# A change to a kernel

A Trainium2 kernel in Tile for eight cores. Each change is traced through the code before it is run; then its result is given, and at the end why.

## The inputs

From the reference program:

~~~python
D_MODEL = 2048
BATCH = 1
SEQ = 2048
DEPTH = 1
D_MIX = D_MODEL
W_POOL = D_MIX // 2
W_LRU = D_MIX - W_POOL
POOL_WINDOWS = (2, 4, 8, 16)
N_POOL_GROUPS = len(POOL_WINDOWS)
POOL_GROUP = W_POOL // N_POOL_GROUPS
N_LRU_HEADS = 4
LRU_HEAD = W_LRU // N_LRU_HEADS
N_DIR = 2
CONV_WIDTH = 4
LRU_C = 8.0
EPS = 1e-6
kernel_name = "bidir_hybrid_pool_rglru_block"
_first_inputs = setup_float32
_narrow_inputs = setup_float32
~~~

The reference program's inputs, by name, type and shape, before any split over the cores:

~~~text
x: bfloat16 [1, 2048, 2048]
c: bfloat16 [1, 2048]
norm_g: bfloat16 [1, 2048]
w_ada: bfloat16 [1, 2048, 6144]
b_ada: bfloat16 [1, 6144]
w_in: bfloat16 [1, 2048, 4096]
b_in: bfloat16 [1, 4096]
w_pool: bfloat16 [1, 4, 256, 256]
b_pool: bfloat16 [1, 4, 256]
pool_scale: bfloat16 [1, 1024]
conv_w: bfloat16 [1, 4, 1024]
conv_b: bfloat16 [1, 1024]
w_gate: bfloat16 [1, 2, 4, 256, 512]
b_gate: bfloat16 [1, 2, 4, 512]
lru_lambda: bfloat16 [1, 2, 1024]
out_norm_pool_g: bfloat16 [1, 1024]
out_norm_lru_g: bfloat16 [1, 1024]
w_out: bfloat16 [1, 2048, 2048]
b_out: bfloat16 [1, 2048]
final_norm_g: bfloat16 [2048]
~~~

## The kernel

This version passes the check below.

~~~python
import numpy as np
import ml_dtypes
from concourse import mybir, bass
from concourse.replica_groups import get_dma_mask_from_physical, logical_to_physical_core_id
from concourse.libnrt import PhysicalAddress
Q = ("core_b", "hbm")
AF = mybir.ActivationFunctionType
ALU = mybir.AluOpType
AX = mybir.AxisListType
BF = mybir.dt.bfloat16
F32 = mybir.dt.float32
NB = 416
LAG = 2
def input_shard_spec():
    return {
        "w_out": (None, None, Q),
        "b_out": (None, Q),
        "final_norm_g": (Q,),
        "conv_w": (None, None, Q),
        "conv_b": (None, Q),
        "w_pool": (None, Q, None, None),
        "b_pool": (None, Q, None),
        "pool_scale": (None, Q),
        "w_gate": (None, None, Q, None, None),
        "b_gate": (None, None, Q, None),
        "lru_lambda": (None, None, Q),
        "out_norm_pool_g": (None, Q),
        "out_norm_lru_g": (None, Q),
    }
def band_tables():
    S = 2048
    tab = np.zeros((8, 128, NB), np.float32)
    for pid in range(8):
        th, q = pid // 4, pid % 4
        w = (2, 4, 8, 16)[q]
        lo, hi = w // 2, w - w // 2 - 1
        def coef(s, t):
            a, b = max(t - lo, 0), min(t + hi, S - 1)
            v = 1.0 / (b - a + 1) if a <= s <= b else 0.0
            return v - (1.0 if s == t else 0.0)
        base = th * 1024
        for slot, j in ((0, 0), (1, 3), (2, 7)):
            for d in range(128):
                t = base + j * 128 + d
                for s in range(max(0, d - 16), min(128, d + 17)):
                    tab[pid, s, slot * 128 + d] = coef(base + j * 128 + s, t)
        for d in range(8):
            t = base + 3 * 128 + d
            for s in range(112, 128):
                tab[pid, s, 384 + d] = coef(base + 2 * 128 + s, t)
            t = base + 3 * 128 + 120 + d
            for s in range(16):
                tab[pid, s, 392 + d] = coef(base + 4 * 128 + s, t)
        if th == 1:
            for d in range(8):
                for s in range(8):
                    tab[pid, s, 400 + d] = coef(base - 8 + s, base + d)
        else:
            for d in range(8):
                for s in range(8):
                    tab[pid, 8 + s, 408 + d] = coef(base + 1024 + s, base + 1016 + d)
    return tab.astype(ml_dtypes.bfloat16)
def mask_tables():
    m = np.zeros((8, 128, 34), np.float32)
    for pid in range(8):
        th, q = pid // 4, pid % 4
        m[pid, :, 0] = 1.0 if th == 1 else 0.0
        m[pid, :, 1] = 1.0 if th == 0 else 0.0
        part = (1 - th) * 4 + q
        v = np.zeros((8, 4), np.float32)
        if th == 1:
            v[part, 0:2] = 1.0
        else:
            v[part, 2:4] = 1.0
        m[pid, :, 2:] = v.reshape(-1)[None, :]
    return m
def kernel(tc, ins, outs):
    nc = tc.nc
    V, A, P, T, S = nc.vector, nc.scalar, nc.gpsimd, nc.tensor, nc.sync
    G8 = [list(range(8))]
    out = outs[0]
    x, w_in, w_ada = ins["x"], ins["w_in"], ins["w_ada"]
    ident_d = nc.inline_tensor(np.eye(128, dtype=ml_dtypes.bfloat16), name="ident_d")
    band_d = nc.inline_tensor(band_tables(), name="band_d")
    mask_d = nc.inline_tensor(mask_tables(), name="mask_d")
    pS = S.partition_id()
    thS, qS = pS // 4, pS & 3
    pP = P.partition_id()
    qP = pP & 3
    pV = V.partition_id()
    thV = pV // 4
    with tc.sbuf_pool(name="main", bufs=1) as mp, tc.psum_pool(name="psum", bufs=8) as pp:
        used = [0]
        def at(name, shape, dt, off=None):
            n = int(np.prod(shape[1:])) * (4 if dt == F32 else 2)
            if off is None:
                off = used[0]
                used[0] = off + (n + 31) // 32 * 32
            return mp.tile(shape, dt, name=name, offset=off)
        def psum(shape=(128, 512), dt=F32):
            return pp.tile(list(shape), dt, name="ps", tag="ps")
        big = at("big", [128, 16448], F32)
        RECV = big[:].rearrange("p (j r f) -> p j r f", j=8, r=8)
        hT = big[:, 0:8192].bitcast(BF).rearrange("p (k t) -> p k t", k=16)
        w_ul = big[:, 8192:10240].bitcast(BF).rearrange("p (k t) -> p k t", k=16)
        w_up = big[:, 10240:12288].bitcast(BF).rearrange("p (k t) -> p k t", k=16)
        w_g = big[:, 12288:16384].bitcast(BF).rearrange("p (k t) -> p k t", k=16)
        a_all = big[:, 8192:12288].rearrange("p (k t) -> p k t", k=4)
        B0 = used[0]
        xt = [at("x%d" % j, [128, 2048], BF) for j in range(8)]
        trs = [at("tr%d" % j, [128, 1024], F32, off=B0 + j * 4096) for j in range(2)]
        tis = [at("ti%d" % j, [128, 1024], BF, off=B0 + 8192 + j * 2048) for j in range(2)]
        a2s = [at("a2%d" % j, [128, 1024], BF, off=B0 + 12288 + j * 2048) for j in range(2)]
        tns = [at("tn%d" % j, [128, 1024], BF, off=B0 + 16384 + j * 2048) for j in range(2)]
        used[0] = B0
        YP = [at("YP%d" % h, [128, 4, 516], F32) for h in range(2)]
        YL = [at("YL%d" % h, [128, 4, 516], F32) for h in range(2)]
        C0 = used[0]
        wada_s = at("wada_s", [128, 16, 512], BF)
        wada_g = at("wada_g", [128, 16, 512], BF, off=C0)
        bx = at("bx", [128, 4, 1024], BF, off=C0)
        vv = at("vv", [128, 4, 1024], BF, off=C0 + 8192)
        hh = at("hh", [128, 4, 1024], BF)
        D0 = used[0]
        w_o = at("w_o", [128, 16, 512], BF)
        xs = [at("xs%d" % j, [128, 2048], BF, off=D0 + j * 4096) for j in range(2)]
        sqj = at("sqj", [128, 2048], BF, off=D0 + 8192)
        xh = at("xh", [16, 2048], BF, off=D0 + 12288)
        wgate = at("wgate", [128, 2, 2, 512], BF)
        wpool = at("wpool", [128, 2, 256], BF)
        ident = at("ident", [128, 128], BF)
        ones = at("ones", [128, 128], BF)
        band = at("band", [128, NB], BF)
        mask = at("mask", [128, 34], F32)
        Vc = at("Vc", [16, 128], BF)
        V1 = at("V1", [68, 128], BF)
        cT = at("cT", [128, 16], F32)
        V2 = at("V2", [36, 128], BF)
        v1T = at("v1T", [128, 68], F32)
        v2T = at("v2T", [128, 36], F32)
        th_c = at("th_c", [128, 16], F32)
        cact = at("cact", [128, 16], BF)
        modl = at("modl", [128, 4], F32)
        MOD = at("MOD", [128, 8, 4], F32)
        gs = at("gs", [128, 16], F32)
        shc = at("shc", [128, 16], BF)
        car = at("car", [128, 2], F32)
        CAR = at("CAR", [128, 8, 2], F32)
        epst = at("epst", [128, 1], F32)
        hv = at("hv", [128, 36], F32)
        bU = at("bU", [128, 2], F32)
        bG = at("bG", [128, 4], F32)
        hG = at("hG", [128, 4], F32)
        kk = at("kk", [128, 24], F32)
        ssx = [at("ssx%d" % j, [128, 1], F32) for j in range(9)]
        rx = [at("rx%d" % j, [128, 1], F32) for j in range(9)]
        mh = at("mh", [128, 16], F32)
        rr = [at("rr%d" % j, [128, 4], F32) for j in range(4)]
        rq = [at("rq%d" % j, [128, 4], F32) for j in range(4)]
        gcol = at("gcol", [128, 4], F32)
        ghi = at("ghi", [128, 4], BF)
        glo = at("glo", [128, 4], F32)
        gate_bc = at("gate_bc", [128, 512], F32)
        gb_bc = at("gb_bc", [128, 512], F32)
        fg_bc = at("fg_bc", [128, 512], BF)
        bo_bc = at("bo_bc", [128, 512], BF)
        hTh = at("hTh", [128, 16, 16], BF)
        U0 = used[0]
        ulru = at("ulru", [128, 2, 1032], BF)
        uc = at("uc", [128, 2, 1024], BF)
        upool = at("upool", [128, 8, 256], BF)
        y2p = at("y2p", [128, 2, 1024], BF, off=used[0] - 4096)
        uhalo = at("uhalo", [16, 256], BF)
        uht = at("uht", [128, 2, 16], BF)
        pooled = at("pooled", [128, 2, 1024], BF)
        yl = at("yl", [128, 2, 1024], BF, off=used[0] - 4096)
        yp = at("yp", [128, 2, 1024], BF)
        y2l = at("y2l", [128, 2, 1024], BF, off=used[0] - 4096)
        payP = [at("payP%d" % h, [128, 516], F32) for h in range(2)]
        payL = [at("payL%d" % h, [128, 516], F32) for h in range(2)]
        zts = [at("zt%d" % h, [128, 512], BF) for h in range(3)]
        yzs = [at("yz%d" % h, [128, 512], BF) for h in range(3)]
        caccs = [at("cacc%d" % h, [128, 512], F32) for h in range(2)]
        dg = at("dg", [128, 8, 128], BF)
        O0 = U0
        t1s = [at("t1_%d" % i, [128, 512], F32, off=O0 + i * 2048) for i in range(2)]
        xbs = [at("xb_%d" % i, [128, 512], F32, off=O0 + 4096 + i * 2048) for i in range(2)]
        xos = [at("xo_%d" % i, [128, 512], BF, off=O0 + 8192 + i * 1024) for i in range(2)]
        pays = [at("po_%d" % i, [128, 257], F32, off=O0 + 8192 + 2048 + i * 1056) for i in range(2)]
        sjunk = at("sjunk", [128, 512], BF, off=O0 + 8192 + 2048 + 2112)
        fss = at("fss", [128, 32], F32)
        E = mybir.EngineType
        order = tc.manual_schedule(engines={E.PE, E.DVE, E.Activation, E.Pool, E.SP})
        order.__enter__()
        rows = lambda ap: ap.rearrange("(k p) -> k p", p=128)
        def ld_win(dst, c0, off, halves=2):
            for h in range(halves):
                k = 16 // halves
                S.dma_start(
                    out=dst[:, h * k:(h + 1) * k, c0:c0 + 256],
                    in_=w_in[0, h * k * 128:(h + 1) * k * 128, bass.ds(qS * 256 + off, 256)].rearrange("(k p) n -> p k n", p=128),
                )
        def ld_x(j):
            S.dma_start(out=xt[j][:], in_=x[0, bass.ds(thS * 1024 + j * 128, 128), :])
        A.dma_start(out=Vc[:], in_=rows(ins["c"][0]))
        A.dma_start(out=ident[:], in_=ident_d[:, :])
        A.dma_start(out=V1[0:16, :], in_=rows(ins["norm_g"][0]))
        A.dma_start(out=V1[16:64, :], in_=rows(ins["b_ada"][0]))
        A.dma_start(out=V1[64:68, :], in_=ins["lru_lambda"][0].rearrange("n (k p) -> (n k) p", p=128))
        ld_x(0)
        ld_x(1)
        for s in range(2):
            S.dma_start(
                out=wada_s[:, :, s * 256:(s + 1) * 256],
                in_=w_ada[0, :, bass.ds(pS * 256 + s * 2048, 256)].rearrange("(k p) n -> p k n", p=128),
            )
        P.dma_start(out=mask[:], in_=mask_d[bass.ds(pP, 1)].rearrange("o p n -> p (o n)"))
        P.dma_start(out=V2[20:28, :], in_=ins["b_gate"][0, :, 0].rearrange("n (k p) -> (n k) p", p=128))
        P.dma_start(out=V2[28:32, :], in_=rows(ins["b_ada"][0, bass.ds(qP * 512 + 4096, 512)]))
        P.dma_start(out=V2[6:8, :], in_=rows(ins["b_pool"][0, 0]))
        P.dma_start(out=V2[8:10, :], in_=rows(ins["pool_scale"][0]))
        P.dma_start(out=V2[32:34, :], in_=rows(ins["out_norm_pool_g"][0]))
        P.dma_start(out=V2[34:36, :], in_=rows(ins["out_norm_lru_g"][0]))
        P.dma_start(out=band[:], in_=band_d[bass.ds(pP, 1)].rearrange("o p n -> p (o n)"))
        ld_win(w_ul, 0, 1024)
        S.dma_start(out=V2[12:20, :], in_=ins["conv_w"][0].rearrange("t (k p) -> (t k) p", p=128))
        S.dma_start(out=V2[10:12, :], in_=rows(ins["conv_b"][0]))
        for i in range(3):
            S.dma_start(out=V2[2 * i:2 * i + 2, :], in_=rows(ins["b_in"][0, bass.ds(qS * 256 + 1024 * (i + 1), 256)]))
        ld_x(2)
        V.memset(mh[:], -0.5)
        V.memset(epst[:], 1e-6)
        V.memset(big[:, 16384:16448], 0.0)
        V.memset(ones[:], 1.0)
        def stat(j, src, rows, vec=False):
            if vec:
                V.scalar_tensor_tensor(out=sqj[0:rows, :], in0=src, scalar=1.0, in1=src, op0=ALU.mult, op1=ALU.mult, accum_out=ssx[j][0:rows, :])
            else:
                A.activation(sqj[0:rows, :], src, AF.Square, accum_out=ssx[j][0:rows, :])
        def stat2(j, rows):
            V.tensor_scalar(ssx[j][0:rows, :], ssx[j][0:rows, :], 1.0 / 2048, 1e-6, op0=ALU.mult, op1=ALU.add)
            P.tensor_tensor(rx[j][0:rows, :], ssx[j][0:rows, :], mh[0:rows, 0:1], op=ALU.pow)
        def pre(j):
            V.tensor_scalar(xs[j % 2][:], xt[j][:], rx[j][:], None, op0=ALU.mult)
        def x_T(ch, K4):
            pt = psum((128, 4, 256), BF)
            for jj in range(2):
                for k in range(4):
                    K = K4 * 4 + k
                    T.transpose(pt[:, k, jj * 128:(jj + 1) * 128], xs[jj][:, K * 128:(K + 1) * 128], ident[:])
            o = hT[:, K4 * 4:K4 * 4 + 4, ch * 256:(ch + 1) * 256]
            if K4 % 2 == 1:
                A.activation(o, pt[:], AF.Copy)
            else:
                V.tensor_copy(o, pt[:])
        def x_chunk(ch):
            for K4 in range(4):
                x_T(ch, K4)
        def u_lru_cols(src, c0, n):
            pu = psum()
            for m in range(2):
                for K in range(16):
                    T.matmul(pu[:, m * n:(m + 1) * n], lhsT=w_ul[:, K, m * 128:(m + 1) * 128], rhs=src[:, K, c0:c0 + n], start=(K == 0), stop=(K == 15))
            return pu
        def u_pool(j, ev=True):
            pu = psum()
            for jj in range(2):
                for K in range(16):
                    T.matmul(pu[:, jj * 256:(jj + 1) * 256], lhsT=hT[:, K, (j + jj) * 128:(j + jj + 1) * 128], rhs=w_up[:, K, :], start=(K == 0), stop=(K == 15))
            if ev:
                A.activation(upool[:, j:j + 2, :].rearrange("p j c -> p (j c)"), pu[:], AF.Copy)
            return pu
        def conv(a, b):
            for m in range(2):
                ct = caccs[m][:, 0:b - a]
                V.tensor_scalar(ct, ulru[:, m, a:b], hv[:, 12 + m:13 + m], hv[:, 10 + m:11 + m], op0=ALU.mult, op1=ALU.add)
                for k in range(1, 4):
                    V.scalar_tensor_tensor(out=(uc[:, m, a:b] if k == 3 else ct), in0=ulru[:, m, a + k:b + k], scalar=hv[:, 12 + k * 2 + m:13 + k * 2 + m], in1=ct, op0=ALU.mult, op1=ALU.add)
        ps = psum()
        T.matmul(ps[:, 0:16], lhsT=Vc[:], rhs=ident[0:16, 0:16], start=True, stop=True)
        V.tensor_copy(cT[:], ps[:, 0:16])
        A.activation(th_c[:], cT[:], AF.Tanh, scale=0.5)
        V.tensor_scalar(th_c[:], th_c[:], 0.5, 0.5, op0=ALU.mult, op1=ALU.add)
        V.tensor_tensor(cact[:], th_c[:], cT[:], op=ALU.mult)
        stat(0, xt[0][:], 128)
        stat(1, xt[1][:], 128, vec=True)
        stat2(0, 128)
        pre(0)
        stat2(1, 128)
        pre(1)
        x_chunk(0)
        ps = psum()
        T.matmul(ps[:, 0:68], lhsT=V1[:], rhs=ident[0:68, 0:68], start=True, stop=True)
        V.tensor_copy(v1T[:], ps[:, 0:68])
        lam = v1T[:, 64:68]
        V.tensor_scalar(kk[:, 0:4], lam, -1.0, None, op0=ALU.mult)
        V.tensor_tensor(kk[:, 4:8], lam, kk[:, 0:4], op=ALU.max)
        A.activation(kk[:, 8:12], kk[:, 4:8], AF.Exp, scale=-1.0)
        A.activation(kk[:, 8:12], kk[:, 8:12], AF.Ln, bias=1.0)
        V.tensor_scalar(kk[:, 0:4], kk[:, 0:4], 0.0, None, op0=ALU.max)
        V.tensor_tensor(kk[:, 8:12], kk[:, 8:12], kk[:, 0:4], op=ALU.add)
        V.tensor_scalar(kk[:, 12:16], kk[:, 8:12], -4.0, None, op0=ALU.mult)
        V.tensor_scalar(kk[:, 20:24], kk[:, 8:12], 4.0, None, op0=ALU.mult)
        psm = psum()
        for j in range(4):
            for K in range(16):
                T.matmul(psm[:, j:j + 1], lhsT=wada_s[:, K, j * 128:(j + 1) * 128], rhs=cact[:, K:K + 1], start=(K == 0), stop=(K == 15))
        V.tensor_copy(modl[:], psm[:, 0:4])
        V.tensor_copy(xt[3][:, 0:4], modl[:])
        with tc.collective(replica_groups=G8, shared_outs=[MOD[:]], sems=1) as cc:
            n = cc.remote_dma_broadcast_einops(MOD[:], modl[:], remote_sem=cc.sems[0], repeat="R p f -> S p R f")
            cc.wait_inc(cc.sems[0], n, acquire=[MOD[:]])
        ld_x(3)
        ld_win(w_up, 0, 0)
        S.dma_start(out=xh[0:8, :], in_=x[0, bass.ds(thS * 1016, 8), :])
        S.dma_start(out=xh[8:16, :], in_=x[0, bass.ds(thS * 1016 + 1024, 8), :])
        ld_x(4)
        ld_x(5)
        ld_x(6)
        ld_x(7)
        for h in range(2):
            S.dma_start(
                out=wada_g[:, h * 8:(h + 1) * 8, :],
                in_=w_ada[0, h * 1024:(h + 1) * 1024, bass.ds(qS * 512 + 4096, 512)].rearrange("(k p) n -> p k n", p=128),
            )
        S.dma_start(out=wgate[:, 0], in_=ins["w_gate"][0, 0, 0].rearrange("(k p) e -> p k e", p=128))
        S.dma_start(out=wgate[:, 1], in_=ins["w_gate"][0, 1, 0].rearrange("(k p) e -> p k e", p=128))
        S.dma_start(out=wpool[:], in_=ins["w_pool"][0, 0].rearrange("(k p) e -> p k e", p=128))
        ld_win(w_g, 0, 2048)
        ld_win(w_g, 256, 3072)
        S.dma_start(out=fg_bc[:], in_=ins["final_norm_g"][:].partition_broadcast(128))
        S.dma_start(out=bo_bc[:], in_=ins["b_out"][0].partition_broadcast(128))
        ps = psum()
        T.matmul(ps[:, 0:36], lhsT=V2[:], rhs=ident[0:36, 0:36], start=True, stop=True)
        r2 = lambda ap: ap.rearrange("p (r i) -> p r i", i=2)
        V.tensor_tensor(r2(gs[:]), MOD[:, :, 2:4], r2(v1T[:, 32:48]), op=ALU.add)
        V.tensor_tensor(r2(shc[:]), MOD[:, :, 0:2], r2(v1T[:, 16:32]), op=ALU.add)
        V.scalar_tensor_tensor(out=gs[:], in0=gs[:], scalar=1.0, in1=v1T[:, 0:16], op0=ALU.add, op1=ALU.mult)
        psb = psum()
        for m in range(2):
            for K in range(16):
                T.matmul(psb[:, m:m + 1], lhsT=w_ul[:, K, m * 128:(m + 1) * 128], rhs=shc[:, K:K + 1], start=(K == 0), stop=(K == 15))
        for K in range(10):
            V.tensor_scalar(w_ul[:, K, :], w_ul[:, K, :], gs[:, K:K + 1], None, op0=ALU.mult)
        for K in range(10, 16):
            A.activation(w_ul[:, K, :], w_ul[:, K, :], AF.Copy, scale=gs[:, K:K + 1])
        stat(2, xt[2][:], 128)
        stat(3, xt[3][:], 128)
        V.tensor_copy(v2T[:], ps[:, 0:36])
        V.tensor_scalar(hv[:], v2T[:], 0.5, None, op0=ALU.mult)
        V.tensor_tensor(bU[:], psb[:, 0:2], v2T[:, 0:2], op=ALU.add)
        def u_ev(pu, ch):
            for m in range(2):
                o = ulru[:, m, 2 + ch * 256: 2 + (ch + 1) * 256]
                if m == 0:
                    V.tensor_scalar(o, pu[:, 0:256], bU[:, 0:1], None, op0=ALU.add)
                else:
                    A.activation(o, pu[:, 256:512], AF.Identity, bias=bU[:, 1:2])
        pu0 = u_lru_cols(hT, 0, 256)
        stat2(2, 128)
        pre(2)
        stat2(3, 128)
        pre(3)
        for K4 in range(2, 4):
            o = w_up[:, K4 * 4:K4 * 4 + 4, :]
            P.tensor_tensor(o, o, gs[:, K4 * 4:K4 * 4 + 4].unsqueeze(2).to_broadcast([128, 4, 256]), op=ALU.mult)
        x_chunk(1)
        u_ev(pu0, 0)
        stat(8, xh[:], 16)
        stat(4, xt[4][:], 128)
        pu = u_lru_cols(hT, 256, 256)
        stat2(8, 16)
        V.tensor_scalar(xh[:], xh[:], rx[8][0:16, :], None, op0=ALU.mult)
        for K in range(8):
            V.tensor_scalar(w_up[:, K, :], w_up[:, K, :], gs[:, K:K + 1], None, op0=ALU.mult)
        ph = psum((128, 16, 16), BF)
        for K in range(16):
            T.transpose(ph[:, K, :], xh[:, K * 128:(K + 1) * 128], ident[0:16, 0:16])
        V.tensor_copy(hTh[:], ph[:])
        stat2(4, 128)
        pre(4)
        u_ev(pu, 1)
        stat(5, xt[5][:], 128)
        u_pool(0)
        puh = u_lru_cols(hTh, 0, 16)
        for m in range(2):
            V.tensor_scalar(ulru[:, m, 0:2], puh[:, m * 16 + 6:m * 16 + 8], bU[:, m:m + 1], mask[:, 0:1], op0=ALU.add, op1=ALU.mult)
            V.tensor_scalar(ulru[:, m, 1026:1027], puh[:, m * 16 + 8:m * 16 + 9], bU[:, m:m + 1], mask[:, 1:2], op0=ALU.add, op1=ALU.mult)
        stat2(5, 128)
        pre(5)
        stat(6, xt[6][:], 128)
        x_chunk(2)
        conv(0, 256)
        stat2(6, 128)
        pre(6)
        stat(7, xt[7][:], 128)
        pu = u_lru_cols(hT, 512, 256)
        stat2(7, 128)
        pre(7)
        u_ev(pu, 2)
        u_pool(2)
        conv(256, 511)
        puh = psum()
        for m in range(2):
            for K in range(16):
                T.matmul(puh[:, m * 16:(m + 1) * 16], lhsT=w_up[:, K, m * 128:(m + 1) * 128], rhs=hTh[:, K, :], start=(K == 0), stop=(K == 15))
        x_chunk(3)
        A.activation(uht[:], puh[:, 0:32].rearrange("p (m t) -> p m t", m=2), AF.Copy)
        conv(511, 767)
        pu = u_lru_cols(hT, 768, 256)
        u_ev(pu, 3)
        conv(767, 1024)
        psm = psum()
        for j in range(4):
            for K in range(16):
                T.matmul(psm[:, j:j + 1], lhsT=wada_g[:, K, j * 128:(j + 1) * 128], rhs=cact[:, K:K + 1], start=(K == 0), stop=(K == 15))
        u_pool(4)
        psg = psum()
        for m in range(4):
            for K in range(16):
                T.matmul(psg[:, m:m + 1], lhsT=w_g[:, K, m * 128:(m + 1) * 128], rhs=shc[:, K:K + 1], start=(K == 0), stop=(K == 15))
        puh = psum((16, 2, 128), BF)
        for m in range(2):
            T.transpose(puh[:, m, :], uht[:, m, :], ident[:])
        def gate_mm(d, e):
            res = []
            for hf in range(2):
                pg = psum()
                for K in range(2):
                    T.matmul(pg[:], lhsT=wgate[:, d, K, e * 128:(e + 1) * 128], rhs=uc[:, K, hf * 512:(hf + 1) * 512], start=(K == 0), stop=(K == 1))
                res.append(pg)
            return res
        def rev(ap, d):
            return ap[:, ::-1] if d else ap
        def lru_gates(i):
            d, m = i // 2, i % 2
            tr, ti = trs[i % 2], tis[i % 2]
            for dst, e, b in ((tr, m, 0), (ti, 2 + m, 2)):
                pr = gate_mm(d, e)
                for hf in range(2):
                    o = rev(dst[:], d)[:, hf * 512:(hf + 1) * 512]
                    A.activation(o, pr[hf][:], AF.Tanh, bias=hv[:, 20 + d * 4 + b + m:21 + d * 4 + b + m])
        def lru_act(i):
            tr, tn = trs[i % 2], tns[i % 2]
            A.activation(a_all[:, i, :], tr[:], AF.Exp, bias=kk[:, 12 + i:13 + i], scale=kk[:, 12 + i:13 + i])
            A.activation(tn[:], tr[:], AF.Tanh, bias=kk[:, 20 + i:21 + i], scale=kk[:, 20 + i:21 + i])
        def lru_vec(i):
            d, m = i // 2, i % 2
            ti, a2, tn = tis[i % 2], a2s[i % 2], tns[i % 2]
            V.tensor_scalar(ti[:], ti[:], 1.0, None, op0=ALU.add)
            P.tensor_tensor(vv[:, i, :], ti[:], rev(uc[:, m, :], d), op=ALU.mult)
            V.tensor_tensor(a2[:], a_all[:, i, :], a_all[:, i, :], op=ALU.mult)
            V.scalar_tensor_tensor(out=bx[:, i, :], in0=a2[:], scalar=1.0, in1=tn[:], op0=ALU.add, op1=ALU.mult)
        def lru_bx(i):
            A.activation(bx[:, i, :], bx[:, i, :], AF.Sqrt)
            V.tensor_tensor(bx[:, i, :], bx[:, i, :], vv[:, i, :], op=ALU.mult)
        def scan(c, init):
            f = lambda t: t[:, bass.ds(c, 1), :].rearrange("p o t -> p (o t)")
            V.tensor_tensor_scan(f(hh), f(a_all), f(bx), initial=init, op0=ALU.mult, op1=ALU.add)
        for h in range(2):
            S.dma_start(
                out=w_o[:, h * 8:(h + 1) * 8, :],
                in_=ins["w_out"][0, h * 1024:(h + 1) * 1024, :].rearrange("(k p) n -> p k n", p=128),
            )
        wo_ops = [lambda K=K: P.tensor_tensor(w_o[:, K, :], w_o[:, K, :], gate_bc[:], op=ALU.mult) for K in range(16)]
        def wo(n):
            for _ in range(min(n, len(wo_ops))):
                wo_ops.pop(0)()
        def band_mix(m, hf):
            pb = psum()
            for jj in range(4):
                j = hf * 4 + jj
                c = jj * 128
                slot = 0 if j == 0 else (2 if j == 7 else 1)
                ms = slice(m * 128, (m + 1) * 128)
                T.matmul(pb[:, c:c + 128], lhsT=upool[:, j, ms], rhs=band[:, slot * 128:(slot + 1) * 128], start=True, stop=False)
                if j > 0:
                    T.matmul(pb[:, c:c + 8], lhsT=upool[:, j - 1, ms], rhs=band[:, 384:392], start=False, stop=False)
                else:
                    T.matmul(pb[:, c:c + 8], lhsT=uhalo[:, ms], rhs=band[0:16, 400:408], start=False, stop=False)
                if j < 7:
                    T.matmul(pb[:, c + 120:c + 128], lhsT=upool[:, j + 1, ms], rhs=band[:, 392:400], start=False, stop=True)
                else:
                    T.matmul(pb[:, c + 120:c + 128], lhsT=uhalo[:, ms], rhs=band[0:16, 408:416], start=False, stop=True)
            V.tensor_copy(pooled[:, m, hf * 512:(hf + 1) * 512], pb[:])
        def pool_mm(m, hf):
            pq = psum()
            for K in range(2):
                T.matmul(pq[:], lhsT=wpool[:, K, m * 128:(m + 1) * 128], rhs=pooled[:, K, hf * 512:(hf + 1) * 512], start=(K == 0), stop=(K == 1))
            V.tensor_scalar(yp[:, m, hf * 512:(hf + 1) * 512], pq[:], v2T[:, 6 + m:7 + m], v2T[:, 8 + m:9 + m], op0=ALU.add, op1=ALU.mult)
        lru_gates(0)
        lru_act(0)
        V.tensor_copy(uhalo[:], puh[:].rearrange("p m c -> p (m c)"))
        V.tensor_tensor(gcol[:], psm[:, 0:4], v2T[:, 28:32], op=ALU.add)
        V.tensor_copy(ghi[:], gcol[:])
        V.tensor_tensor(glo[:], gcol[:], ghi[:], op=ALU.subtract)
        for i in range(4):
            V.tensor_scalar(dg[:, i, :], ident[:], gcol[:, i:i + 1], None, op0=ALU.mult)
            V.tensor_scalar(dg[:, 4 + i, :], ident[:], glo[:, i:i + 1], None, op0=ALU.mult)
        V.tensor_tensor(bG[:], psg[:, 0:4], v2T[:, 2:6], op=ALU.add)
        V.tensor_scalar(hG[:], bG[:], 0.5, None, op0=ALU.mult)
        lru_vec(0)
        pgt = psum()
        for i in range(4):
            T.matmul(pgt[:, i * 128:(i + 1) * 128], lhsT=ones[:], rhs=dg[:, i, :], start=True, stop=False)
            T.matmul(pgt[:, i * 128:(i + 1) * 128], lhsT=ones[:], rhs=dg[:, 4 + i, :], start=False, stop=True)
        pu6 = u_pool(6, ev=False)
        V.tensor_copy(gate_bc[:], pgt[:])
        lru_gates(1)
        lru_act(1)
        V.tensor_copy(upool[:, 6:8, :].rearrange("p j c -> p (j c)"), pu6[:])
        lru_vec(1)
        P.tensor_tensor(gb_bc[:], gate_bc[:], bo_bc[:], op=ALU.mult)
        wo(1)
        for m in range(2):
            for hf in range(2):
                band_mix(m, hf)
        lru_gates(2)
        lru_act(2)
        lru_vec(2)
        wo(2)
        for K in range(16):
            V.tensor_scalar(w_g[:, K, :], w_g[:, K, :], gs[:, K:K + 1], None, op0=ALU.mult)
        lru_gates(3)
        lru_act(3)
        lru_vec(3)
        for m in range(2):
            for hf in range(2):
                pool_mm(m, hf)
        wo(8)
        zi = [0]
        def g_mm(c0, hf):
            res = []
            for m in range(2):
                pg = psum()
                for K in range(16):
                    T.matmul(pg[:], lhsT=w_g[:, K, c0 + m * 128:c0 + (m + 1) * 128], rhs=hT[:, K, hf * 512:(hf + 1) * 512], start=(K == 0), stop=(K == 15))
                res.append(pg)
            return res
        def g_ev(res, g0, y, pay, hf):
            for m in range(2):
                pg = res[m]
                zt, yz = zts[zi[0] % 3], yzs[zi[0] % 3]
                zi[0] += 1
                A.activation(zt[:], pg[:], AF.Tanh, bias=hG[:, g0 + m:g0 + m + 1], scale=0.5)
                V.scalar_tensor_tensor(out=yz[:], in0=pg[:], scalar=bG[:, g0 + m:g0 + m + 1], in1=y[:, m, hf * 512:(hf + 1) * 512], op0=ALU.add, op1=ALU.mult)
                gn = hv[:, 32 + g0 + m:33 + g0 + m]
                V.tensor_scalar(zt[:], zt[:], gn, gn, op0=ALU.mult, op1=ALU.add)
                V.tensor_tensor(pay[:, m * 256:(m + 1) * 256].bitcast(BF), zt[:], yz[:], op=ALU.mult)
        def sumsq(y2, pays):
            pss = psum()
            for j in range(8):
                for m in range(2):
                    T.matmul(pss[:, j:j + 1], lhsT=y2[:, m, j * 128:(j + 1) * 128], rhs=ones[:, 0:1], start=(m == 0), stop=(m == 1))
            for hf in range(2):
                V.tensor_copy(pays[hf][:, 512:516], pss[:, hf * 4:hf * 4 + 4])
        def arms(fn):
            for arm in tc.SwitchCoreId([mybir.EngineType.Pool], n=128):
                fn(arm)
        def target(arm, rank):
            base = arm.logical - arm.logical % 8
            dst = logical_to_physical_core_id(base + rank, arm.node_id_4, trn_type="TRN2")
            pa = PhysicalAddress.from_phys(dst, node_id=arm.node_id_4)
            return pa, get_dma_mask_from_physical(arm.pa.phys, dst), dst
        def count(arm, senders):
            base = arm.logical - arm.logical % 8
            tot = 0
            for s in senders:
                p = logical_to_physical_core_id(base + s, arm.node_id_4, trn_type="TRN2")
                tot += bin(get_dma_mask_from_physical(p, arm.pa.phys)).count("1")
            return tot
        with tc.collective(replica_groups=G8, shared_outs=[CAR[:]] + [t[:] for t in YP + YL], sems=5) as cc:
            sC = cc.sems[0]
            def gather(Y, pay, sem):
                def fn(arm):
                    r = arm.logical % 8
                    g0 = r - r % 4
                    for t in range(4):
                        pa, mk, _ = target(arm, g0 + t)
                        cc.remote_dma(Y[:, r % 4, :], pay[:], remote_sem=sem, pid=pa.pnc, routing_id=pa.rid, dma_engine_mask=mk)
                    cc.wait_inc(sem, count(arm, range(g0, g0 + 4)), acquire=[Y[:]])
                arms(fn)
            gp0 = g_mm(0, 0)
            for i in range(4):
                lru_bx(i)
            for m in range(2):
                scan(thV * 2 + m, 0.0)
                V.tensor_copy(car[:, m:m + 1], hh[:, bass.ds(thV * 2 + m, 1), 1023:1024].rearrange("p o t -> p (o t)"))
            n = cc.remote_dma_broadcast_einops(CAR[:], car[:], remote_sem=sC, repeat="R p f -> S p R f")
            cc.wait_inc(sC, n, acquire=[CAR[:]])
            g_ev(gp0, 0, yp, payP[0], 0)
            for m in range(2):
                A.activation(y2p[:, m, :], yp[:, m, :], AF.Square)
            gp1 = g_mm(0, 1)
            sumsq(y2p, payP)
            gather(YP[0], payP[0], cc.sems[1])
            for m in range(2):
                c = 2 - thV * 2 + m
                part = (pV + 4) & 7
                V.tensor_copy(car[:, m:m + 1], CAR[:, bass.ds(part, 1), m:m + 1].rearrange("p o t -> p (o t)"))
                scan(c, car[:, m:m + 1])
                V.tensor_tensor(yl[:, m, :], hh[:, m, :], hh[:, 2 + m, ::-1], op=ALU.add)
            g_ev(gp1, 0, yp, payP[1], 1)
            gather(YP[1], payP[1], cc.sems[2])
            for m in range(2):
                A.activation(y2l[:, m, :], yl[:, m, :], AF.Square)
            wo(32)
            gl0 = g_mm(256, 0)
            sumsq(y2l, payL)
            g_ev(gl0, 2, yl, payL[0], 0)
            gather(YL[0], payL[0], cc.sems[3])
            P.memset(big[:, 8192:12288], 0.0)
            gl1 = g_mm(256, 1)
            g_ev(gl1, 2, yl, payL[1], 1)
            gather(YL[1], payL[1], cc.sems[4])
        def rnorm(Y, i):
            V.tensor_reduce(rr[i][:], Y[:, :, 512:516].rearrange("p s j -> p j s"), axis=AX.X, op=ALU.add)
            V.tensor_scalar(rr[i][:], rr[i][:], 1.0 / 1024, 1e-6, op0=ALU.mult, op1=ALU.add)
            P.tensor_tensor(rq[i][:], rr[i][:], mh[:, 0:4], op=ALU.pow)
        def oproj(Y, j, k0):
            po = psum()
            jj = j % 4
            for K in range(8):
                T.matmul(po[:], lhsT=Y[j // 4][:, K // 2, (K % 2) * 256 + jj * 64:(K % 2) * 256 + (jj + 1) * 64].bitcast(BF), rhs=w_o[:, k0 + K, :], start=(K == 0), stop=(K == 7))
            return po
        fts = lambda j: (fss[:, j * 2:j * 2 + 2], fss[:, 16 + j * 2:18 + j * 2])
        def final_a(j):
            ft, fr = fts(j)
            V.tensor_reduce(ft, RECV[:, j, :, 256:257].rearrange("p (t s) o -> p t (s o)", s=4), axis=AX.X, op=ALU.add, apply_absolute_value=True)
            A.activation(fr, ft, AF.Sqrt, scale=1.0 / 2048, bias=epst[:])
        def final_b(j):
            ft, fr = fts(j)
            V.reciprocal(fr, fr)
            for t in range(2):
                o = RECV[:, j, t * 4:(t + 1) * 4, 0:256].bitcast(BF)
                if t == 0 or j >= 6:
                    V.tensor_scalar(o, o, fr[:, t:t + 1], None, op0=ALU.mult)
                else:
                    A.activation(o, o, AF.Copy, scale=fr[:, t:t + 1])
                S.dma_start(out=out[0, t * 1024 + j * 128:t * 1024 + (j + 1) * 128, :].rearrange("p (s n) -> p s n", s=4), in_=o)
        def ld_xo(j):
            b = j % 2
            S.dma_start(out=xos[b][:], in_=x[0, bass.ds(thS * 1024 + j * 128, 128), bass.ds(qS * 512, 512)])
            P.tensor_tensor(xbs[b][:], xos[b][:], gb_bc[:], op=ALU.add)
        with tc.collective(replica_groups=G8, shared_outs=[big[:]], sems=8) as cc:
            for h in range(2):
                rnorm(YP[h], h)
            ld_xo(0)
            rnorm(YL[0], 2)
            ld_xo(1)
            for j in range(8):
                b = j % 2
                if j == 2:
                    rnorm(YL[1], 3)
                if j >= LAG:
                    final_a(j - LAG)
                pP = oproj(YP, j, 0)
                V.scalar_tensor_tensor(out=t1s[b][:], in0=pP[:], scalar=rq[j // 4][:, j % 4:j % 4 + 1], in1=xbs[b][:], op0=ALU.mult, op1=ALU.add)
                pL = oproj(YL, j, 8)
                V.scalar_tensor_tensor(out=t1s[b][:], in0=pL[:], scalar=rq[2 + j // 4][:, j % 4:j % 4 + 1], in1=t1s[b][:], op0=ALU.mult, op1=ALU.add)
                A.activation(sjunk[:], t1s[b][:], AF.Square, accum_out=pays[b][:, 256:257])
                (V if j >= 6 else P).tensor_tensor(pays[b][:, 0:256].bitcast(BF), t1s[b][:], fg_bc[:], op=ALU.mult)
                def fn(arm, j=j, b=b):
                    r = arm.logical % 8
                    pa, mk, _ = target(arm, 0)
                    cc.remote_dma(RECV[:, j, r, :], pays[b][:], remote_sem=cc.sems[j], pid=pa.pnc, routing_id=pa.rid, dma_engine_mask=mk)
                    if r == 0:
                        cc.wait_inc(cc.sems[j], count(arm, range(8)), acquire=[RECV[:, j]])
                arms(fn)
                if j + 2 < 8:
                    ld_xo(j + 2)
                if j >= LAG:
                    final_b(j - LAG)
            for j in range(8 - LAG, 8):
                final_a(j)
                final_b(j)
        order.__exit__(None, None, None)
~~~

## The check

Each version is built for the chip and then run in the instruction-level simulator with its race detector on. The run must end, and the outputs must be finite and agree with the reference within bounds. A version can fail by a data race, a semaphore race, a deadlock, NaN or inf, wrong values, a read of memory that it has not written, or a refusal by the build. The simulator fills memory that was never written with NaN and refuses most reads of bytes that still belong to an earlier tile. Tile gives a tile its slot at its first write; tiles of one tag take their slots in the order in which the code first writes them, while other ready work may be reordered; a deadlock over slots is found when the kernel is built.

## Change 1, to the kernel above

~~~diff
--- before.py
+++ after.py
@@ -169,25 +169,25 @@
         ulru = at("ulru", [128, 2, 1032], BF)
         uc = at("uc", [128, 2, 1024], BF)
         upool = at("upool", [128, 8, 256], BF)
+        Y2 = used[0] - 4096
         y2p = at("y2p", [128, 2, 1024], BF, off=used[0] - 4096)
         uhalo = at("uhalo", [16, 256], BF)
         uht = at("uht", [128, 2, 16], BF)
         pooled = at("pooled", [128, 2, 1024], BF)
         yl = at("yl", [128, 2, 1024], BF, off=used[0] - 4096)
         yp = at("yp", [128, 2, 1024], BF)
-        y2l = at("y2l", [128, 2, 1024], BF, off=used[0] - 4096)
+        y2l = at("y2l", [128, 2, 1024], BF, off=Y2)
         payP = [at("payP%d" % h, [128, 516], F32) for h in range(2)]
         payL = [at("payL%d" % h, [128, 516], F32) for h in range(2)]
         zts = [at("zt%d" % h, [128, 512], BF) for h in range(3)]
         yzs = [at("yz%d" % h, [128, 512], BF) for h in range(3)]
         caccs = [at("cacc%d" % h, [128, 512], F32) for h in range(2)]
         dg = at("dg", [128, 8, 128], BF)
-        O0 = U0
-        t1s = [at("t1_%d" % i, [128, 512], F32, off=O0 + i * 2048) for i in range(2)]
-        xbs = [at("xb_%d" % i, [128, 512], F32, off=O0 + 4096 + i * 2048) for i in range(2)]
-        xos = [at("xo_%d" % i, [128, 512], BF, off=O0 + 8192 + i * 1024) for i in range(2)]
-        pays = [at("po_%d" % i, [128, 257], F32, off=O0 + 8192 + 2048 + i * 1056) for i in range(2)]
-        sjunk = at("sjunk", [128, 512], BF, off=O0 + 8192 + 2048 + 2112)
+        t1s = [at("t1_%d" % i, [128, 512], F32, off=C0 + i * 2048) for i in range(2)]
+        xbs = [at("xb_%d" % i, [128, 512], F32, off=C0 + 4096 + i * 2048) for i in range(2)]
+        xo = at("xo", [128, 8, 512], BF, off=C0 + 8192)
+        pays = [at("po_%d" % i, [128, 257], F32, off=U0 + i * 1056) for i in range(2)]
+        sjunk = at("sjunk", [128, 512], BF, off=U0 + 2112)
         fss = at("fss", [128, 32], F32)
         E = mybir.EngineType
         order = tc.manual_schedule(engines={E.PE, E.DVE, E.Activation, E.Pool, E.SP})
@@ -288,36 +288,30 @@
         pre(0)
         stat2(1, 128)
         pre(1)
-        x_chunk(0)
         ps = psum()
         T.matmul(ps[:, 0:68], lhsT=V1[:], rhs=ident[0:68, 0:68], start=True, stop=True)
         V.tensor_copy(v1T[:], ps[:, 0:68])
-        lam = v1T[:, 64:68]
-        V.tensor_scalar(kk[:, 0:4], lam, -1.0, None, op0=ALU.mult)
-        V.tensor_tensor(kk[:, 4:8], lam, kk[:, 0:4], op=ALU.max)
-        A.activation(kk[:, 8:12], kk[:, 4:8], AF.Exp, scale=-1.0)
-        A.activation(kk[:, 8:12], kk[:, 8:12], AF.Ln, bias=1.0)
-        V.tensor_scalar(kk[:, 0:4], kk[:, 0:4], 0.0, None, op0=ALU.max)
-        V.tensor_tensor(kk[:, 8:12], kk[:, 8:12], kk[:, 0:4], op=ALU.add)
-        V.tensor_scalar(kk[:, 12:16], kk[:, 8:12], -4.0, None, op0=ALU.mult)
-        V.tensor_scalar(kk[:, 20:24], kk[:, 8:12], 4.0, None, op0=ALU.mult)
+        x_T(0, 0)
+        x_T(0, 1)
         psm = psum()
         for j in range(4):
             for K in range(16):
                 T.matmul(psm[:, j:j + 1], lhsT=wada_s[:, K, j * 128:(j + 1) * 128], rhs=cact[:, K:K + 1], start=(K == 0), stop=(K == 15))
         V.tensor_copy(modl[:], psm[:, 0:4])
         V.tensor_copy(xt[3][:, 0:4], modl[:])
+        x_T(0, 2)
+        x_T(0, 3)
         with tc.collective(replica_groups=G8, shared_outs=[MOD[:]], sems=1) as cc:
             n = cc.remote_dma_broadcast_einops(MOD[:], modl[:], remote_sem=cc.sems[0], repeat="R p f -> S p R f")
             cc.wait_inc(cc.sems[0], n, acquire=[MOD[:]])
         ld_x(3)
-        ld_win(w_up, 0, 0)
         S.dma_start(out=xh[0:8, :], in_=x[0, bass.ds(thS * 1016, 8), :])
         S.dma_start(out=xh[8:16, :], in_=x[0, bass.ds(thS * 1016 + 1024, 8), :])
         ld_x(4)
         ld_x(5)
         ld_x(6)
         ld_x(7)
+        ld_win(w_up, 0, 0)
         for h in range(2):
             S.dma_start(
                 out=wada_g[:, h * 8:(h + 1) * 8, :],
@@ -340,11 +334,11 @@
         for m in range(2):
             for K in range(16):
                 T.matmul(psb[:, m:m + 1], lhsT=w_ul[:, K, m * 128:(m + 1) * 128], rhs=shc[:, K:K + 1], start=(K == 0), stop=(K == 15))
-        for K in range(10):
+        stat(2, xt[2][:], 128)
+        for K in range(12):
             V.tensor_scalar(w_ul[:, K, :], w_ul[:, K, :], gs[:, K:K + 1], None, op0=ALU.mult)
-        for K in range(10, 16):
+        for K in range(12, 16):
             A.activation(w_ul[:, K, :], w_ul[:, K, :], AF.Copy, scale=gs[:, K:K + 1])
-        stat(2, xt[2][:], 128)
         stat(3, xt[3][:], 128)
         V.tensor_copy(v2T[:], ps[:, 0:36])
         V.tensor_scalar(hv[:], v2T[:], 0.5, None, op0=ALU.mult)
@@ -361,67 +355,59 @@
         pre(2)
         stat2(3, 128)
         pre(3)
-        for K4 in range(2, 4):
-            o = w_up[:, K4 * 4:K4 * 4 + 4, :]
-            P.tensor_tensor(o, o, gs[:, K4 * 4:K4 * 4 + 4].unsqueeze(2).to_broadcast([128, 4, 256]), op=ALU.mult)
         x_chunk(1)
         u_ev(pu0, 0)
         stat(8, xh[:], 16)
         stat(4, xt[4][:], 128)
+        stat2(4, 128)
+        pre(4)
+        stat(5, xt[5][:], 128)
         pu = u_lru_cols(hT, 256, 256)
+        stat2(5, 128)
+        pre(5)
         stat2(8, 16)
         V.tensor_scalar(xh[:], xh[:], rx[8][0:16, :], None, op0=ALU.mult)
-        for K in range(8):
-            V.tensor_scalar(w_up[:, K, :], w_up[:, K, :], gs[:, K:K + 1], None, op0=ALU.mult)
+        x_chunk(2)
+        u_ev(pu, 1)
+        stat(6, xt[6][:], 128)
+        stat2(6, 128)
+        pre(6)
+        stat(7, xt[7][:], 128)
+        pu = u_lru_cols(hT, 512, 256)
         ph = psum((128, 16, 16), BF)
         for K in range(16):
             T.transpose(ph[:, K, :], xh[:, K * 128:(K + 1) * 128], ident[0:16, 0:16])
         V.tensor_copy(hTh[:], ph[:])
-        stat2(4, 128)
-        pre(4)
-        u_ev(pu, 1)
-        stat(5, xt[5][:], 128)
-        u_pool(0)
         puh = u_lru_cols(hTh, 0, 16)
+        stat2(7, 128)
+        pre(7)
+        x_chunk(3)
+        u_ev(pu, 2)
+        lam = v1T[:, 64:68]
+        V.tensor_scalar(kk[:, 0:4], lam, -1.0, None, op0=ALU.mult)
+        V.tensor_tensor(kk[:, 4:8], lam, kk[:, 0:4], op=ALU.max)
+        A.activation(kk[:, 8:12], kk[:, 4:8], AF.Exp, scale=-1.0)
+        A.activation(kk[:, 8:12], kk[:, 8:12], AF.Ln, bias=1.0)
+        V.tensor_scalar(kk[:, 0:4], kk[:, 0:4], 0.0, None, op0=ALU.max)
+        V.tensor_tensor(kk[:, 8:12], kk[:, 8:12], kk[:, 0:4], op=ALU.add)
+        V.tensor_scalar(kk[:, 12:16], kk[:, 8:12], -4.0, None, op0=ALU.mult)
+        V.tensor_scalar(kk[:, 20:24], kk[:, 8:12], 4.0, None, op0=ALU.mult)
         for m in range(2):
             V.tensor_scalar(ulru[:, m, 0:2], puh[:, m * 16 + 6:m * 16 + 8], bU[:, m:m + 1], mask[:, 0:1], op0=ALU.add, op1=ALU.mult)
             V.tensor_scalar(ulru[:, m, 1026:1027], puh[:, m * 16 + 8:m * 16 + 9], bU[:, m:m + 1], mask[:, 1:2], op0=ALU.add, op1=ALU.mult)
-        stat2(5, 128)
-        pre(5)
-        stat(6, xt[6][:], 128)
-        x_chunk(2)
-        conv(0, 256)
-        stat2(6, 128)
-        pre(6)
-        stat(7, xt[7][:], 128)
-        pu = u_lru_cols(hT, 512, 256)
-        stat2(7, 128)
-        pre(7)
-        u_ev(pu, 2)
-        u_pool(2)
-        conv(256, 511)
-        puh = psum()
-        for m in range(2):
-            for K in range(16):
-                T.matmul(puh[:, m * 16:(m + 1) * 16], lhsT=w_up[:, K, m * 128:(m + 1) * 128], rhs=hTh[:, K, :], start=(K == 0), stop=(K == 15))
-        x_chunk(3)
-        A.activation(uht[:], puh[:, 0:32].rearrange("p (m t) -> p m t", m=2), AF.Copy)
-        conv(511, 767)
+        for K4 in range(4):
+            o = w_up[:, K4 * 4:K4 * 4 + 4, :]
+            P.tensor_tensor(o, o, gs[:, K4 * 4:K4 * 4 + 4].unsqueeze(2).to_broadcast([128, 4, 256]), op=ALU.mult)
         pu = u_lru_cols(hT, 768, 256)
+        conv(0, 511)
         u_ev(pu, 3)
-        conv(767, 1024)
-        psm = psum()
-        for j in range(4):
-            for K in range(16):
-                T.matmul(psm[:, j:j + 1], lhsT=wada_g[:, K, j * 128:(j + 1) * 128], rhs=cact[:, K:K + 1], start=(K == 0), stop=(K == 15))
-        u_pool(4)
+        conv(511, 1023 - 256)
+        conv(1023 - 256, 1024)
+        u_pool(0)
         psg = psum()
         for m in range(4):
             for K in range(16):
                 T.matmul(psg[:, m:m + 1], lhsT=w_g[:, K, m * 128:(m + 1) * 128], rhs=shc[:, K:K + 1], start=(K == 0), stop=(K == 15))
-        puh = psum((16, 2, 128), BF)
-        for m in range(2):
-            T.transpose(puh[:, m, :], uht[:, m, :], ident[:])
         def gate_mm(d, e):
             res = []
             for hf in range(2):
@@ -488,46 +474,57 @@
             for K in range(2):
                 T.matmul(pq[:], lhsT=wpool[:, K, m * 128:(m + 1) * 128], rhs=pooled[:, K, hf * 512:(hf + 1) * 512], start=(K == 0), stop=(K == 1))
             V.tensor_scalar(yp[:, m, hf * 512:(hf + 1) * 512], pq[:], v2T[:, 6 + m:7 + m], v2T[:, 8 + m:9 + m], op0=ALU.add, op1=ALU.mult)
+        V.tensor_tensor(bG[:], psg[:, 0:4], v2T[:, 2:6], op=ALU.add)
+        V.tensor_scalar(hG[:], bG[:], 0.5, None, op0=ALU.mult)
+        u_pool(2)
         lru_gates(0)
         lru_act(0)
-        V.tensor_copy(uhalo[:], puh[:].rearrange("p m c -> p (m c)"))
+        psm = psum()
+        for j in range(4):
+            for K in range(16):
+                T.matmul(psm[:, j:j + 1], lhsT=wada_g[:, K, j * 128:(j + 1) * 128], rhs=cact[:, K:K + 1], start=(K == 0), stop=(K == 15))
         V.tensor_tensor(gcol[:], psm[:, 0:4], v2T[:, 28:32], op=ALU.add)
         V.tensor_copy(ghi[:], gcol[:])
         V.tensor_tensor(glo[:], gcol[:], ghi[:], op=ALU.subtract)
+        u_pool(4)
+        lru_gates(1)
+        lru_act(1)
+        lru_vec(0)
         for i in range(4):
             V.tensor_scalar(dg[:, i, :], ident[:], gcol[:, i:i + 1], None, op0=ALU.mult)
             V.tensor_scalar(dg[:, 4 + i, :], ident[:], glo[:, i:i + 1], None, op0=ALU.mult)
-        V.tensor_tensor(bG[:], psg[:, 0:4], v2T[:, 2:6], op=ALU.add)
-        V.tensor_scalar(hG[:], bG[:], 0.5, None, op0=ALU.mult)
-        lru_vec(0)
+        u_pool(6)
+        puh = psum()
+        for m in range(2):
+            for K in range(16):
+                T.matmul(puh[:, m * 16:(m + 1) * 16], lhsT=w_up[:, K, m * 128:(m + 1) * 128], rhs=hTh[:, K, :], start=(K == 0), stop=(K == 15))
+        A.activation(uht[:], puh[:, 0:32].rearrange("p (m t) -> p m t", m=2), AF.Copy)
+        lru_gates(2)
+        lru_act(2)
+        lru_vec(1)
+        puh = psum((16, 2, 128), BF)
+        for m in range(2):
+            T.transpose(puh[:, m, :], uht[:, m, :], ident[:])
+        V.tensor_copy(uhalo[:], puh[:].rearrange("p m c -> p (m c)"))
         pgt = psum()
         for i in range(4):
             T.matmul(pgt[:, i * 128:(i + 1) * 128], lhsT=ones[:], rhs=dg[:, i, :], start=True, stop=False)
             T.matmul(pgt[:, i * 128:(i + 1) * 128], lhsT=ones[:], rhs=dg[:, 4 + i, :], start=False, stop=True)
-        pu6 = u_pool(6, ev=False)
         V.tensor_copy(gate_bc[:], pgt[:])
-        lru_gates(1)
-        lru_act(1)
-        V.tensor_copy(upool[:, 6:8, :].rearrange("p j c -> p (j c)"), pu6[:])
-        lru_vec(1)
-        P.tensor_tensor(gb_bc[:], gate_bc[:], bo_bc[:], op=ALU.mult)
-        wo(1)
         for m in range(2):
             for hf in range(2):
                 band_mix(m, hf)
-        lru_gates(2)
-        lru_act(2)
+        lru_gates(3)
+        lru_act(3)
         lru_vec(2)
-        wo(2)
         for K in range(16):
             V.tensor_scalar(w_g[:, K, :], w_g[:, K, :], gs[:, K:K + 1], None, op0=ALU.mult)
-        lru_gates(3)
-        lru_act(3)
-        lru_vec(3)
         for m in range(2):
             for hf in range(2):
                 pool_mm(m, hf)
-        wo(8)
+        lru_vec(3)
+        P.tensor_tensor(gb_bc[:], gate_bc[:], bo_bc[:], op=ALU.mult)
+        wo(4)
         zi = [0]
         def g_mm(c0, hf):
             res = []
@@ -588,27 +585,32 @@
                 V.tensor_copy(car[:, m:m + 1], hh[:, bass.ds(thV * 2 + m, 1), 1023:1024].rearrange("p o t -> p (o t)"))
             n = cc.remote_dma_broadcast_einops(CAR[:], car[:], remote_sem=sC, repeat="R p f -> S p R f")
             cc.wait_inc(sC, n, acquire=[CAR[:]])
+            S.dma_start(
+                out=xo[:],
+                in_=x[0, bass.ds(thS * 1024, 1024), bass.ds(qS * 512, 512)].rearrange("(j p) n -> p j n", p=128),
+            )
             g_ev(gp0, 0, yp, payP[0], 0)
             for m in range(2):
                 A.activation(y2p[:, m, :], yp[:, m, :], AF.Square)
-            gp1 = g_mm(0, 1)
+            gl0 = g_mm(256, 0)
             sumsq(y2p, payP)
             gather(YP[0], payP[0], cc.sems[1])
+            wo(5)
             for m in range(2):
                 c = 2 - thV * 2 + m
                 part = (pV + 4) & 7
                 V.tensor_copy(car[:, m:m + 1], CAR[:, bass.ds(part, 1), m:m + 1].rearrange("p o t -> p (o t)"))
                 scan(c, car[:, m:m + 1])
                 V.tensor_tensor(yl[:, m, :], hh[:, m, :], hh[:, 2 + m, ::-1], op=ALU.add)
+            for m in range(2):
+                A.activation(y2l[:, m, :], yl[:, m, :], AF.Square)
+            gp1 = g_mm(0, 1)
+            g_ev(gl0, 2, yl, payL[0], 0)
+            sumsq(y2l, payL)
             g_ev(gp1, 0, yp, payP[1], 1)
+            gather(YL[0], payL[0], cc.sems[3])
             gather(YP[1], payP[1], cc.sems[2])
-            for m in range(2):
-                A.activation(y2l[:, m, :], yl[:, m, :], AF.Square)
-            wo(32)
-            gl0 = g_mm(256, 0)
-            sumsq(y2l, payL)
-            g_ev(gl0, 2, yl, payL[0], 0)
-            gather(YL[0], payL[0], cc.sems[3])
+            wo(16)
             P.memset(big[:, 8192:12288], 0.0)
             gl1 = g_mm(256, 1)
             g_ev(gl1, 2, yl, payL[1], 1)
@@ -638,24 +640,23 @@
                 else:
                     A.activation(o, o, AF.Copy, scale=fr[:, t:t + 1])
                 S.dma_start(out=out[0, t * 1024 + j * 128:t * 1024 + (j + 1) * 128, :].rearrange("p (s n) -> p s n", s=4), in_=o)
-        def ld_xo(j):
+        def mk_xb(j):
             b = j % 2
-            S.dma_start(out=xos[b][:], in_=x[0, bass.ds(thS * 1024 + j * 128, 128), bass.ds(qS * 512, 512)])
-            P.tensor_tensor(xbs[b][:], xos[b][:], gb_bc[:], op=ALU.add)
+            P.tensor_tensor(xbs[b][:], xo[:, j, :], gb_bc[:], op=ALU.add)
         with tc.collective(replica_groups=G8, shared_outs=[big[:]], sems=8) as cc:
             for h in range(2):
                 rnorm(YP[h], h)
-            ld_xo(0)
+            mk_xb(0)
             rnorm(YL[0], 2)
-            ld_xo(1)
+            mk_xb(1)
             for j in range(8):
                 b = j % 2
                 if j == 2:
                     rnorm(YL[1], 3)
+                pP = oproj(YP, j, 0)
+                V.scalar_tensor_tensor(out=t1s[b][:], in0=pP[:], scalar=rq[j // 4][:, j % 4:j % 4 + 1], in1=xbs[b][:], op0=ALU.mult, op1=ALU.add)
                 if j >= LAG:
                     final_a(j - LAG)
-                pP = oproj(YP, j, 0)
-                V.scalar_tensor_tensor(out=t1s[b][:], in0=pP[:], scalar=rq[j // 4][:, j % 4:j % 4 + 1], in1=xbs[b][:], op0=ALU.mult, op1=ALU.add)
                 pL = oproj(YL, j, 8)
                 V.scalar_tensor_tensor(out=t1s[b][:], in0=pL[:], scalar=rq[2 + j // 4][:, j % 4:j % 4 + 1], in1=t1s[b][:], op0=ALU.mult, op1=ALU.add)
                 A.activation(sjunk[:], t1s[b][:], AF.Square, accum_out=pays[b][:, 256:257])
@@ -668,7 +669,7 @@
                         cc.wait_inc(cc.sems[j], count(arm, range(8)), acquire=[RECV[:, j]])
                 arms(fn)
                 if j + 2 < 8:
-                    ld_xo(j + 2)
+                    mk_xb(j + 2)
                 if j >= LAG:
                     final_b(j - LAG)
             for j in range(8 - LAG, 8):
~~~

### Trace

1. The diff in order.
- Layout: `Y2` names upool's offset and `y2l` moves there from yp. `t1s`, `xbs`, `xo` sit at C0, C0+4096, C0+8192. `pays` and `sjunk` sit at U0.
- Prologue: the V1 product precedes `x_T(0, …)`, which is split around the `psm` product. The lam/kk arithmetic moves down and `ld_win(w_up…)` moves behind `ld_x(7)`.
- w_ul scaling is split 12/4, with `stat(2)` ahead of it.
- x/u section: stats, `pre`, `x_chunk`, the halo, w_up scaling (all on Pool), the convs (now 0–511, 511–767, 767–1024) and `u_pool` are reordered.
- LRU section: `psm` on wada_g, `dg`, the halo transpose and `lru_vec` move. `pu6` becomes a plain `u_pool(6)`. `wo` counts become 4, 5, 16.
- Exchange section: one `xo` DMA appears, `gl0` precedes `gp1`, and YL[0] is gathered before YP[1].
- Tail: `mk_xb` replaces `ld_xo`, and `final_a` follows the first t1s write.

2. Bytes at C0. wada_s and wada_g take 16·512·2 = 16384, so hh starts at C0+16384. bx is [0, 8192) and vv is [8192, 16384). t1s takes [0, 4096), xbs [4096, 8192), and xo is 8·512·2 = 8192 bytes, exactly [8192, 16384). Is vv finished when xo lands? Its last reader is `V.tensor_tensor(bx…, vv[:, i, :])` in `lru_bx(3)`, coded before both scans and before the `xo` DMA, so the DMA has a tracked dependency on that read. bx is last read by the second `scan(c, …)`, while t1s and xbs are first written in the last collective. hh is not touched.

3. Bytes at U0. ulru is 2·1032·2 = 4128 bytes. `pays` end at 1056+1028 = 2084, and sjunk is [2112, 3136). ulru is last read by `conv(1023 - 256, 1024)`, far earlier. No growth occurs, because every moved tile has an explicit offset and ends inside bytes that the layout already reserves.

4. Does `y2l` on `Y2` collide with y2p or upool? upool is 8·256·2 = 4096 bytes, so Y2 is its start, which is also y2p's. upool is last read in `band_mix`; y2p is last read in `sumsq(y2p, payP)`, coded before the `y2l` activation. The write on ScalarE therefore follows those PE reads through a dependency. The move is also needed: `g_ev(gp1, 0, yp, …)` now reads yp after y2l is written, and yp no longer shares bytes with it.

5. Prologue. `x_T(0, 0..3)` all read xs[0] and xs[1] after `pre(0)` and `pre(1)`, and the next `pre(2)` comes after all four. v1T is copied before gs uses it. `ld_x(3)` still follows the `xt[3][:, 0:4]` copy in code. w_up is loaded later, yet its first use is the Pool scaling.

6. xs reuse. `pre(4)`, `pre(5)` follow `x_chunk(1)`; `x_chunk(2)` follows them; `pre(6)` and `pre(7)` come next; then `x_chunk(3)`. Each chunk reads the right pair. `xh` is scaled by V after `stat2(8)` and then transposed into hTh before `puh = u_lru_cols(hTh, 0, 16)`. The w_o loads over xs, sqj and xh come after all of this.

7. Python name `pu`: the 256 product is evicted by `u_ev(pu, 1)` before the 512 product rebinds it. `u_ev(pu, 2)` precedes the 768 product, and `u_ev(pu, 3)` follows that. `puh` is consumed into ulru columns 0:2 and 1026:1027 before the later rebinding.

8. Convs. `conv(0, 511)` reads up to column 511+3 = 514 exclusive; chunks 0 and 1 fill 2 to 514 and the halo fills 0:2. `conv(511, 767)` reads to 770, filled by chunk 2. The last reads to 1027: chunk 3 ends at 1026 and the halo gives 1026. ct widths are 511, 256 and 257, within 512. uc is complete before the first `gate_mm`.

9. Does a_all overwrite live weights in `big`? a_all rows 0 and 1 are 8192–10240 (w_ul); rows 2 and 3 are 10240–12288 (w_up). `lru_act(0)` and `lru_act(1)` follow the last w_ul product (768). `u_pool(4)`, `u_pool(6)` and the w_up/hTh halo product all come before `lru_act(2)`, which first hits w_up. Those PE reads are coded earlier on the same tile, so the ScalarE write waits for them. w_g is separate, and psg reads it with shc before V scales it.

10. wada_g against bx/vv. `psm` now follows `lru_act(0)`, but `lru_vec(0)`, the first writer of vv and bx, comes after `lru_act(1)`. The order holds.

11. Double buffers trs, tis, a2s, tns. The order is gates 0, 1, vec 0, gates 2, vec 1, gates 3, vec 2, vec 3. Gates 2 rewrite slot 0 after vec 0; gates 3 rewrite slot 1 after vec 1. vec 2 reads slot 0 from act 2, and vec 3 reads slot 1 from act 3. kk is computed before `lru_act(0)`.

12. Halo and gate. uht is filled, transposed into (16, 2, 128) and copied to uhalo before `band_mix`. upool 6:8 is now evicted by ScalarE inside `u_pool(6)`. dg is written before pgt reads it, and gate_bc before gb_bc and every `wo`. `wo(4)`, `wo(5)`, `wo(16)` apply 4+5+7 = 16 rows, all before `oproj`.

13. PSUM slots, eight of one tag. Around `x_chunk(3)`: pu, puh, four transposes, and ph at most, 7. In the exchange, in code order: gp0 is evicted, then gl0 (2), pss, gp1 (2), pss, gl1 (2). Could engines cross? PE waits for ScalarE y2p, then y2l. ScalarE issues y2p, y2l, tanh gl0, tanh gp1. V evicts pss, scans, forms yl, then evicts gl0, the second pss, and gp1. y2l needs only yl and the first sumsq, while gp1 needs two free slots with 3 to 5 held. No cycle appears.

14. Gathers. Semaphores stay distinct: sems[1], [3], [2], [4]. All cores use the same sequence on Pool, so no core waits for a payload a peer sends only later. payL[0] has its columns 0:512 from `g_ev(gl0…)` and 512:516 from `sumsq(y2l, payL)` before the gather; payP[1] likewise. YP and YL overlay B0 tiles, whose last uses in `lru_vec(3)` precede the collective.

15. Tail. At j = 2, V does the t1s write from xbs[0], made by `mk_xb(2)`, which Pool issues after arm j = 0; then `final_a(0)` reads RECV acquired in that arm. Only rank 0 has a `wait_inc` in these arms, for the payloads that all eight cores send. At j = 7 `mk_xb` is already done. xo is read up to `xo[:, 7, :]`, filled by one DMA whose view `(j p) n -> p j n` matches [128, 8, 512] in bf16, as x does in `xt`. No use of `xos`, `O0` or `ld_xo` remains.

16. Weighing. No fault was found. The riskiest new access is `lru_act(2)` over w_up, closed by `u_pool(6)` and the halo product being coded ahead of it; next is y2l on y2p, closed by the earlier `sumsq(y2p, payP)`. The arithmetic is the same apart from which engine does it. The version is expected to pass.

Verdict before the run: it passes the check (chance of passing: 88 in 100).

### Result

The version passed the check.

## Why change 1 passed

A near version deadlocked:

~~~text
concourse.bass_interp.DeadlockException: Deadlock detected!
Tile y2l_207 (needed by I-2122, InstActivation from kernel.py::605) is waiting for a slot of tag 'offset=173152 bytes=4096 bufs=1 align_bytes=32' of pool 'main' (bufs=1); all of that tag's slots are held by yp_206.
If the tiles on a line above must be live at the same time, raise bufs= for their tag or give some of them another tag.
If tiles on the same bytes must be live at the same time, give one of them other bytes, for example with offset= or a larger ring window.
Core 0, ins I-2123, InstActivation from kernel.py::605 deadlocked waiting for instruction I-2122, InstActivation from kernel.py::605 to start in instruction I-2123
[cut]
~~~

From that version to this one:

~~~diff
--- before.py
+++ after.py
@@ -170,4 +170,5 @@
         uc = at("uc", [128, 2, 1024], BF)
         upool = at("upool", [128, 8, 256], BF)
+        Y2 = used[0] - 4096
         y2p = at("y2p", [128, 2, 1024], BF, off=used[0] - 4096)
         uhalo = at("uhalo", [16, 256], BF)
@@ -176,5 +177,5 @@
         yl = at("yl", [128, 2, 1024], BF, off=used[0] - 4096)
         yp = at("yp", [128, 2, 1024], BF)
-        y2l = at("y2l", [128, 2, 1024], BF, off=used[0] - 4096)
+        y2l = at("y2l", [128, 2, 1024], BF, off=Y2)
         payP = [at("payP%d" % h, [128, 516], F32) for h in range(2)]
         payL = [at("payL%d" % h, [128, 516], F32) for h in range(2)]
~~~

The place most open to breaking is the square of `yl` into `y2l`. In the new order `A.activation(y2l[:, m, :], yl[:, m, :], AF.Square)` is written before `g_ev(gp1, 0, yp, payP[1], 1)`, so `yp` still has readers when `y2l` is first written.

`y2l = at(..., off=Y2)` keeps it right. `Y2` is the start of `upool`, shared with `y2p`; their last readers, `band_mix` and `sumsq(y2p, payP)`, come earlier in code.

The near version left `y2l` at `used[0] - 4096`, the bytes of `yp`. Its message says so: `y2l_207` waits for the slot at offset 173152, 4096 bytes, held by `yp_206`. That slot is free only after the `yp` read in `g_ev(gp1, …)` on VectorE. VectorE first runs `g_ev(gl0, …)`, which needs `zt` from ScalarE's tanh, and that tanh sits behind the `y2l` squares under `manual_schedule`. The cycle follows from the code; the message prints the slot wait and I-2123 waiting behind I-2122.

The rule, from the code and the message: a tile gets shared bytes only when the earlier tile's last reader is done, so that reader must not depend on the new tile's first write. Before the change both `g_ev` calls on `yp` preceded the `y2l` squares.

The trace in hindsight. The forecast was right. Step 4 decided it: it saw that `g_ev(gp1, 0, yp, …)` now reads `yp` after `y2l` is written, and that the move to `Y2` is needed. Step 13 then followed the engines' order and found that the squares need only `yl` and the first `sumsq`. Recounted: 4+5+7 = 16 `wo` rows, and conv reads up to 514, 770 and 1027. Step 14 reaches a true conclusion from the order on Pool, yet by default `cc.wait_inc` itself executes nothing and holds no engine: later accesses of the `acquire=` buffers wait, and the first reads of `YP` and `YL`, in `rnorm`, come after all four gathers. The run settles the overlays at C0 and U0 in the simulator; a chip was not run.

To carry over. When a change moves the first write of a tile that shares bytes ahead of a remaining read of the tile now holding them, check whether that read, through in-order engine queues, waits on the moved write. If it does, that order needs separate bytes.
